# A change to a kernel

A Trainium2 kernel in raw Bass. Each change is traced through the code before it is run; then its result is given, and at the end why.

## The inputs

From the reference program:

~~~python
D_MODEL = 1024
BATCH = 1
SEQ = 256
DEPTH = 1
CHUNK = 64
N_ATTN_HEADS = 8
HEAD_DIM = 64
ATTN_WIDTH = N_ATTN_HEADS * HEAD_DIM
CONV_GROUPS = 8
CONV_WIDTH_CH = 512
CONV_K = 3
Q_BLOCK = 128
FFN_HIDDEN = int(math.ceil(8 * D_MODEL / 3 / 256) * 256)
RMS_EPS = 1e-6
_COLS = [ATTN_WIDTH, ATTN_WIDTH, ATTN_WIDTH, N_ATTN_HEADS,
         CONV_WIDTH_CH, CONV_WIDTH_CH, CONV_WIDTH_CH,
         D_MODEL, D_MODEL]
IN_COLS = sum(_COLS)
_SPLITS = list(np.cumsum(_COLS)[:-1])
MEM_LEN = 256
RET_HEADS = 4
RET_HEAD_DIM = 128
RET_WIDTH = RET_HEADS * RET_HEAD_DIM
DIFF_HEADS = 4
DIFF_HALF_DIM = 64
DIFF_V_DIM = 2 * DIFF_HALF_DIM
DIFF_WIDTH = DIFF_HEADS * DIFF_V_DIM
MIX_WIDTH = RET_WIDTH + DIFF_WIDTH
IN_COLS_2 = 4 * RET_WIDTH + 3 * DIFF_WIDTH
MEM_HEADS = 4
MEM_HEAD_DIM = D_MODEL // MEM_HEADS
D_FF = 2816
CHUNK_2 = 128
EPS = 1e-6
NEG_BIG = -1e30
_drawn_inputs = setup_inputs
def setup_inputs(seed=0):
    out = dict(first_inputs(seed))
    for name, value in second_inputs(seed + 1).items():
        if name != "x":
            out[name + "_2"] = value
    return out
def setup_inputs(seed=0):
    import zlib
    import numpy as np
    out = dict(_drawn_inputs(seed))
    spreads = {}
    factors = {'norm_ffn1_2': 8.0,
     'norm_mix_2': 4.164,
     'ret_norm_2': 8.0,
     'diff_q_norm_2': 8.0,
     'diff_k_norm_2': 8.0,
     'diff_norm_2': 64.0,
     'norm_mem_q_2': 8.0,
     'norm_mem_kv_2': 8.0,
     'mem_q_norm_2': 8.0,
     'mem_k_norm_2': 8.0,
     'norm_ffn2_2': 26.08,
     'norm_out_2': 8.384}
    for name, (base, spread) in spreads.items():
        noise = np.random.default_rng([zlib.crc32(name.encode()), seed]).standard_normal(out[name].shape)
        drawn = base * np.exp(spread * noise) if base else spread * noise
        out[name] = __import__('jax').numpy.asarray(drawn.astype(out[name].dtype))
    for name, factor in factors.items():
        out[name] = (out[name] * factor).astype(out[name].dtype)
    return out
~~~

## The kernel

This version passes the check below. Parts that the changes do not touch are left out, as marked.

~~~python
from contextlib import ExitStack
import concourse.bass as bass
from concourse import mybir
F32 = mybir.dt.float32
F32R = mybir.dt.float32r
ALU = mybir.AluOpType
ACT = mybir.ActivationFunctionType
AX = mybir.AxisListType.X
P = 128
T = 256
D = 1024
KD = D // P
HID = 2816
PAIRS = HID // (2 * P)
# ... lines 15 to 17 left out
LAM_INIT = 0.2
Q, K, V, GB, GC, HC, GATE_C, GATE_A = 0, 2, 4, 6, 8, 10, 12, 16
BR0, BR1, OUT1, MEMK = 20, 22, 24, 28
FFN = [32, 69, 128]
MEMV = 65
DQ, DK, RV, RQ, RK, DV, RG = 102, 104, 106, 108, 110, 112, 114
OUT2, MEMQ, OUTM = 116, 120, 124
CHUNKS = 161
FFN_CHUNKS = 3 * PAIRS
# ... lines 27 to 34 left out
A_TOKX, A_F, A_LOGF, A_CUM = 0, 1, 2, 3
# ... lines 36 to 44 left out
G_MIX_PRE, G_MIX_POST, G_FFN_PRE, G_FFN_POST = 0, 8, 16, 24
G_FFN1, G_MIX2, G_MEMQ, G_MEMKV, G_FFN2, G_OUT = 32, 40, 48, 56, 64, 72
CONV, RETN, DIFN, MQN, MKN, DQN, DKN, LAMQ, LAMK, BF = 80, 92, 93, 94, 96, 98, 99, 100, 101, 102
C_ID, C_ONE, C_BD, C_TRI, C_CAUSAL, C_END = 0, 128, 256, 384, 640, 896
def build(nc, a, out):
    with ExitStack() as ctx:
        def sb(name, shape, dt=F32):
            return ctx.enter_context(nc.sbuf_tensor(name, shape, dt))
        def sem(name):
            return ctx.enter_context(nc.semaphore(name))
# ... lines 55 to 57 left out
        x_T = sb("x_T", [P, KD, T])
        act_hi = sb("act_hi", [P, KD, T], F32R)
        act_lo = sb("act_lo", [P, KD, T], F32R)
        mix_hi = sb("mix_hi", [P, KD, T], F32R)
        mix_lo = sb("mix_lo", [P, KD, T], F32R)
        ffn_hi = sb("ffn_hi", [P, 2, T], F32R)
        ffn_lo = sb("ffn_lo", [P, 2, T], F32R)
        k_mem = sb("k_mem", [P, KD, T])
        v_mem = sb("v_mem", [P, 2, D])
        rs = sb("rs", [P, T])
        rs_post = sb("rs_post", [P, T])
        rs_mem = sb("rs_mem", [P, T])
        std = sb("std", [P, T])
        tok = sb("tok", [P, 2])
        tok_mem = sb("tok_mem", [P, 2])
        sq_acc = sb("sq_acc", [P, 2, T])
        sq_tmp = sb("sq_tmp", [P, 2, T])
        h_sq = sb("h_sq", [P, 2, T])
        h_std = sb("h_std", [P, 2, T])
        q_pad = sb("q_pad", [P, 2, 4, T])
        k_T = sb("k_T", [P, 4, T])
        v_tok = sb("v_tok", [P, 2, 512])
        L0 = sb("L0", [P, 8, P])
        L1 = sb("L1", [P, 8, T])
        gate = sb("gate", [P, 16, T])
        const = sb("const", [P, C_END])
# ... lines 84 to 89 stand in the diff
        logf_tok = sb("logf_tok", [P, 2, 8])
        c_tok = sb("c_tok", [P, 2, 8])
        small = sb("small", [P, 64])
        eps_t = sb("eps_t", [P, 1])
        natural = gate[:, 0:8, :].rearrange("p a b -> p (a b)").rearrange("p (t d) -> p t d", t=2)
# ... lines 95 to 98 left out
        wf_hi = mix_hi[:, 0:4, :].rearrange("p a b -> p (a b)").rearrange("p (k n) -> p k n", k=KD)
        wf_lo = mix_lo[:, 0:4, :].rearrange("p a b -> p (a b)").rearrange("p (k n) -> p k n", k=KD)
# ... lines 101 to 120 left out
        ident = const[:, C_ID:C_ID + P]
        ones = const[:, C_ONE:C_ONE + P]
        halves = const[:, C_BD:C_BD + P]
        tri = const[:, C_TRI:C_TRI + T]
        causal = const[:, C_CAUSAL:C_CAUSAL + T]
# ... lines 126 to 129 left out
        lam, lam_e, lam_p = small[:, 1:2], small[:, 2:4], small[:, 4:6]
        bank = [ctx.enter_context(nc.psum_tensor(f"bank{i}", [P, 512], F32)) for i in range(8)]
        pair = [b[:, :].rearrange("p (a t) -> p a t", a=2) for b in bank]
        quad = [b[:, :].rearrange("p (a t) -> p a t", a=4) for b in bank]
# ... lines 134 to 139 stand in the diff
        zeroed, par_turned, par_ready = sem("zeroed"), sem("par_turned"), sem("par_ready")
        x_turned, x_done = sem("x_turned"), sem("x_done")
        act_hi_done, act_lo_done = sem("act_hi_done"), sem("act_lo_done")
        sq_done, sum_done, std_done, rs_done = sem("sq_done"), sem("sum_done"), sem("std_done"), sem("rs_done")
        aux_done, aux_free = sem("aux_done"), sem("aux_free")
        hsq_done, hn_done = sem("hsq_done"), sem("hn_done")
        wf_hi_done, wf_lo_done = sem("wf_hi_done"), sem("wf_lo_done")
        fz_done, fexp_done, fln_done = sem("fz_done"), sem("fexp_done"), sem("fln_done")
        logf_done = sem("logf_done")
        lg_done, lg_free, max_done, exp_done = sem("lg_done"), sem("lg_free"), sem("max_done"), sem("exp_done")
        p_done, tp_done, tp_free, pv_done = sem("p_done"), sem("tp_done"), sem("tp_free"), sem("pv_done")
        mixhi_done, mixlo_done = sem("mixhi_done"), sem("mixlo_done")
        hc_done, z_done, y_done = sem("hc_done"), sem("z_done"), sem("y_done")
        gates_done, br_free, merged = sem("gates_done"), sem("br_free"), sem("merged")
        memt_turned, memt_done = sem("memt_turned"), sem("memt_done")
        mem_hi_done, mem_lo_done = sem("mem_hi_done"), sem("mem_lo_done")
        m_done, down_done = sem("m_done"), sem("down_done")
        silu_done, h_done = sem("silu_done"), sem("h_done")
        ffn_hi_done, ffn_lo_done = sem("ffn_hi_done"), sem("ffn_lo_done")
        lam_done, lamx_done = sem("lam_done"), sem("lamx_done")
        sc_done, at_done, ro_done, rg_done = sem("sc_done"), sem("at_done"), sem("ro_done"), sem("rg_done")
        xc_done, ro_sum = sem("xc_done"), sem("ro_sum")
        diff_done = sem("diff_done")
        dve_step, pool_step, act_step = sem("dve_step"), sem("pool_step"), sem("act_step")
# ... lines 164 to 169 stand in the diff
        @block.sync
        def _(sp):
            def slot(c):
                return c % RING
            def free(c):
                if isinstance(c, int) and c < RING:
                    return
                sp.wait_ge(lo_done, c - RING + 1)
            def whole(c, w, col, place):
                free(c)
                sp.dma_start(stage[:, place, :].rearrange("p (k n) -> p k n", k=KD),
                             w.rearrange("(k p) n -> p k n", p=P)[:, :, bass.ds(col, 2 * P)]
                             ).then_inc(landed[place], 16)
            def rows(c, w, r, n, col, width, place):
                free(c)
                sp.dma_start(stage[:, place, :].rearrange("p (k n) -> p k n", k=n),
                             w[bass.ds(r, n * P), col:col + width].rearrange("(k p) n -> p k n", p=P)
                             ).then_inc(landed[place], 16)
            def wholes(c, w, col, n):
                for i in range(n):
                    whole(c + i, w, col + 256 * i, slot(c + i))
            def feed_forward(base, w_g, g_col, w_u, u_col, w_d):
                whole(base, w_g, g_col, slot(base))
                whole(base + 1, w_u, u_col, slot(base + 1))
                with sp.Fori(0, PAIRS - 2) as t:
                    c = base + 2 + t * 3
                    whole(c, w_g, t * 256 + (g_col + 256), slot(base + 2))
                    rows(c + 1, w_d, t * 256, 2, 0, D, slot(base + 3))
                    whole(c + 2, w_u, t * 256 + (u_col + 256), slot(base + 4))
                last = base + FFN_CHUNKS - 1
                whole(last - 3, w_g, (PAIRS - 1) * 256 + g_col, slot(last - 3))
# ... lines 201 to 208 stand in the diff
            wholes(OUT1, a["w_out"][0], 0, 4)
            wholes(MEMK, a["mem_w_kv_2"][0], 0, 4)
            feed_forward(FFN[0], a["w_gate_up"][0], 0, a["w_gate_up"][0], HID, a["w_down"][0])
            wholes(MEMV, a["mem_w_kv_2"][0], D, 4)
            feed_forward(FFN[1], a["ffn1_w1_2"][0], 0, a["ffn1_w3_2"][0], 0, a["ffn1_w2_2"][0])
            for c, col in ((DQ, 2048), (DK, 2560), (RV, 1024), (RQ, 0), (RK, 512), (DV, 3072), (RG, 1536)):
                wholes(c, w_in2, col, 2)
            wholes(OUT2, a["w_out_2"][0], 0, 4)
            wholes(MEMQ, a["mem_w_q_2"][0], 0, 4)
            wholes(OUTM, a["mem_w_o_2"][0], 0, 4)
            feed_forward(FFN[2], a["ffn2_w1_2"][0], 0, a["ffn2_w3_2"][0], 0, a["ffn2_w2_2"][0])
            for j in range(2):
                sp.wait_ge(nat_done[0], j + 1)
                store(sp, 0, j)
            sp.wait_ge(stored, 64)
        @block.tensor
        def _(pe):
# ... lines 226 to 233 left out
            def up(c, hi, lo, ready=None, base=0, u=None, place=None, bank_no=None):
                u = upnum(c) if u is None else u
                place = c % RING if place is None else place
                dst = pair[UP + (u % 2 if bank_no is None else bank_no)]
                up_bank(c, u)
                wh = w_hi[:, place, :].rearrange("p (k n) -> p k n", k=KD)
                wl = w_lo[:, place, :].rearrange("p (k n) -> p k n", k=KD)
                for m in range(2):
                    for k in range(KD):
                        if m == 0 and ready is not None:
                            pe.wait_ge(ready, base + k + 1)
                        mm = three(dst[:, m, :], wh[:, k, m * P:m * P + P], wl[:, k, m * P:m * P + P],
                                   hi[:, k, :], lo[:, k, :], k == 0, k == KD - 1)
                mm.then_inc(used, 1)
# ... lines 248 to 258 left out
            def sums(n):
                pe.wait_ge(sq_done, n + 1)
                if n:
                    pe.wait_ge(std_done, n)
                pe.matmul(bank[SUM][:, 0:T], ones, sq_acc[:, 0, :], start=True, stop=False)
                pe.matmul(bank[SUM][:, 0:T], ones, sq_acc[:, 1, :], start=False, stop=True).then_inc(sum_done, 1)
# ... lines 265 to 267 left out
            def turn_rs(n, which, norm):
                pe.wait_ge(rs_done, norm + 1)
                aux(n)
                pe.transpose(bank[AUX][:, 0:P], which[:, 0:P], ident)
                pe.transpose(bank[AUX][:, P:2 * P], which[:, P:T], ident).then_inc(aux_done, 1)
# ... lines 273 to 293 left out
            def ffn_chunk(c, base, f, i, first, place):
# ... lines 295 to 300 left out
                for m in range(KD):
# ... lines 302 to 306 left out
                    if last and m % 2 and m < KD - 1:
                        mm.then_inc(down_done, 1)
                mm.then_inc(used, 1)
            def feed_forward(f, prep, norm, extra=None):
                base, u0 = FFN[f], UP_FFN[f]
                up(base, act_hi, act_lo, act_lo_done, 8 * prep)
                if extra is not None:
                    extra()
                sums(norm)
# ... lines 316 to 324 left out
                    body(t, "")
                t = PAIRS - 2
                c = base + 2 + t * 3
                up(c, act_hi, act_lo, u=u0 + 2 + t * 2, bank_no=0)
                up(c + 1, act_hi, act_lo, u=u0 + 3 + t * 2, bank_no=1)
# ... lines 330 to 353 stand in the diff
            for k in range(KD):
                mm = three(bank[AUX][:, 0:T], wf_hi[:, k, :], wf_lo[:, k, :], act_hi[:, k, :], act_lo[:, k, :],
                           k == 0, k == KD - 1)
# ... lines 357 to 363 left out
            for t in range(2):
                mm = pe.transpose(bank[AUX][:, t * P:t * P + P], logf[:, t * P:t * P + P], ident)
# ... lines 366 to 368 left out
            pe.matmul(bank[AUX][:, 0:8], tri[:, 0:P], logf_tok[:, 0, :], start=True, stop=True)
            pe.matmul(bank[AUX][:, 8:16], tri[:, P:T], logf_tok[:, 0, :], start=True, stop=False)
            pe.matmul(bank[AUX][:, 8:16], tri[:, 0:P], logf_tok[:, 1, :], start=False, stop=True)
            pe.matmul(bank[AUX][0:8, T:2 * T], logf_tok[:, 0, :], tri, start=True, stop=False)
            pe.matmul(bank[AUX][0:8, T + P:2 * T], logf_tok[:, 1, :], tri[:, 0:P],
# ... lines 374 to 512 left out
            for b in range(2):
                pe.wait_ge(ro_sum, b + 1)
                aux(A_MEAN[b])
                pe.matmul(bank[AUX][:, :], ones, ret_o[:, 2 * b:2 * b + 2, :], start=True, stop=True).then_inc(aux_done, 1)
# ... lines 517 to 585 left out
            pe.wait_ge(std_done, 9)
            for t in range(2):
                for i in range(2):
                    mm = pe.matmul(bank[SUM][:, t:t + 1], sq_acc[:, i, t * P:t * P + P], ones[:, 0:1],
# ... lines 590 to 592 left out
        def _(act):
            copy, table_exp = ACT.Copy, ACT.Exp
            def hi(c, place=None):
                place = c % RING if place is None else place
                if isinstance(c, int):
                    act.wait_ge(landed[place], 16 * (c // RING + 1))
                    if c >= RING:
                        act.wait_ge(used, c - RING + 1)
                    act.activation(w_hi[:, place, :], stage[:, place, :], copy).then_inc(hi_done, 1)
            def hi_in_loop(t, first):
                place = first % RING
# ... lines 604 to 616 stand in the diff
                act.wait_ge(sum_done, n + 1)
                if n:
                    act.wait_ge(rs_done, n)
                act.activation(std[:, :], bank[SUM][:, 0:T], ACT.Sqrt, bias=eps, scale=1.0 / D).then_inc(std_done, 1)
            def head_deviation(n, j, width, both):
# ... lines 622 to 624 left out
                to, of = (h_std[:, 0, :], bank[AUX][:, 0:T]) if both else (h_std[:, :, :], pair[AUX])
                act.activation(to, of, ACT.Sqrt, bias=eps, scale=1.0 / width).then_inc(aux_free, 1)
# ... lines 627 to 633 left out
            def feed_forward(f):
                base, u0 = FFN[f], UP_FFN[f]
# ... lines 636 to 638 left out
                def hidden_hi(t, i, after, to):
                    act.wait_ge(h_done, t + (f * PAIRS + i + 1))
                    if after is not None:
                        act.wait_ge(used, after)
                    act.activation(to, h_T, copy).then_inc(ffn_hi_done, 1)
                hidden(0, 0)
                hidden_hi(0, 0, None if f == 0 else FFN[f - 1] + FFN_CHUNKS, ffn_hi[:, :, :])
# ... lines 646 to 651 left out
                last = base + FFN_CHUNKS - 1
                hi(last - 1)
                hidden(PAIRS - 2, 1)
                hi(last)
# ... lines 656 to 699 stand in the diff
            act.wait_ge(fz_done, 1)
            act.activation(fe[0:8, :], fe[0:8, :], table_exp).then_inc(fexp_done, 1)
            act.wait_ge(fexp_done, 1)
            act.activation(fe[0:8, :], fe[0:8, :], ACT.Ln, bias=1.0).then_inc(fln_done, 1)
# ... lines 704 to 749 left out
            for i in range(4):
# ... lines 751 to 753 left out
                act.activation(act_hi[:, 2 * i:2 * i + 2, :], gate_c[:, 2 * i:2 * i + 2, :], copy).then_inc(act_hi_done, 2)
# ... lines 755 to 757 left out
            for b in range(KD):
# ... lines 759 to 761 left out
                act.activation(mix_hi[:, b, :], mem_T[:, b, :], copy,
                               scale=par[:, G_MEMKV + b:G_MEMKV + b + 1]).then_inc(mem_hi_done, 1)
            deviation(1)
            hi(29)
            hi(30)
            hi(31)
# ... lines 768 to 774 stand in the diff
            head_deviation(A_KMEM[2], H_KMEM + 2, T, True)
            head_deviation(A_KMEM[3], H_KMEM + 3, T, True)
            deviation(3)
            warm(ACT.Silu)
            hi(35)
            feed_forward(0)
            warm(ACT.Sqrt)
            hi(66)
# ... lines 783 to 789 stand in the diff
            deviation(5)
            warm(ACT.Silu)
            hi(72)
# ... lines 793 to 799 stand in the diff
            hi(106)
            for j in range(4):
                hi(107 + j)
                head_deviation(A_DIFF[j], H_DIFF + j, 64, False)
# ... lines 804 to 815 left out
            for i in range(2):
                act.wait_ge(up_free, upnum(RG + i) + 1)
# ... lines 818 to 822 left out
            for b in range(4):
                src = ret_o if b < 2 else diff_o
                act.wait_ge(y_done, 4 + b + 1)
                if b == 0:
                    act.wait_ge(used, MEMV + 4)
                i = 2 * (b % 2)
# ... lines 829 to 835 stand in the diff
            hi(124)
            hi(125)
            def mem_exps(h):
                act.wait_ge(max_done, 4 + h + 1)
                for t in range(2):
                    i = 2 * h + t
                    e = act.activation(p_mem[:, i, :], pair[ACC + h % 2][:, t, :], table_exp, bias=nmax[:, i:i + 1],
                                       scale=1.0 / 16, accum_out=psum_[:, i:i + 1])
# ... lines 844 to 865 left out
            mem_out(2)
            mem_hi(2)
            mem_out(3)
# ... lines 869 to 875 stand in the diff
            hi(131)
            feed_forward(2)
            warm(ACT.Sqrt)
            for b in range(KD):
                act.wait_ge(x_done, 24 + b // 2 + 1)
                if b in (4, 6):
                    act.activation((h_std if b == 4 else h_sq)[:, :, :], x_T[:, b:b + 2, :], ACT.Square
                                   ).then_inc(hsq_done, 1)
                act.activation(m_T[:, b, :], x_T[:, b, :], copy, scale=par[:, G_OUT + b:G_OUT + b + 1]).then_inc(res_done, 1)
            act.wait_ge(sum_done, 10)
            act.activation(tok_std, bank[SUM][:, 0:2], ACT.Sqrt, bias=eps, scale=1.0 / D).then_inc(std_done, 1)
            act.wait_ge(rs_done, 10)
            for j in range(2):
                act.wait_ge(res_turned, j + 1)
                act.activation(natural[:, 0, 512 * j:512 * j + 512], back[2 * j][:, :], copy, scale=tok[:, 0:1]
# ... lines 891 to 895 left out
        def _(dve):
            steps = [0]
            def then(ins):
                steps[0] += 1
                ins.then_inc(dve_step, 1)
                dve.wait_ge(dve_step, steps[0])
            def over(r, n=2, p=slice(0, P)):
                return r[p, None, :].to_broadcast([p.stop - p.start, n, T])
            def lo(c):
                place = c % RING
                dve.wait_ge(hi_done, c + 1)
                dve.tensor_tensor(w_lo[:, place, :], stage[:, place, :], w_hi[:, place, :].bitcast(F32),
                                  ALU.subtract).then_inc(lo_done, 1)
            def lo_in_loop(t, first):
                place = first % RING
# ... lines 911 to 920 stand in the diff
                dve.wait_ge(std_done, n + 1)
                dve.reciprocal(to[:, :], std[:, :]).then_inc(rs_done, 1)
                dve.wait_ge(rs_done, n + 1)
# ... lines 924 to 928 left out
            def scaled_tok(c, to, r):
                src = result(c)
                dve.tensor_scalar(to[0], src[:, 0, :], r[:, 0:1], None, ALU.mult)
                dve.tensor_scalar(to[1], src[:, 1, :], r[:, 1:2], None, ALU.mult).then_inc(up_free, 1)
            def keep_tok(n, to):
                dve.wait_ge(aux_done, n + 1)
                dve.tensor_copy(to[:, :], bank[AUX][:, 0:2 * P:P]).then_inc(aux_free, 1)
                dve.wait_ge(aux_free, n + 1)
            def head_norm(n, j, both, apply):
                dve.wait_ge(aux_free, n + 1)
                r = h_std[:, 0, :] if both else h_std[:, :, :]
                then(dve.reciprocal(r, r))
# ... lines 941 to 950 left out
            def read_scores(g, first):
# ... lines 952 to 955 left out
                for i in range(2):
                    m = 2 * b + i
                    src = pair[ACC + b][:, i, 0:nk]
                    if first == 0:
                        ins = dve.scalar_tensor_tensor(L[:, m, :], src, c_tok[:, qt, m:m + 1],
                                                       causal[:, T - nk:T], ALU.add, ALU.add)
                    else:
                        ins = dve.scalar_tensor_tensor(L[:, m, :], src, 0.125, alibi[:, b, T - nk:T],
# ... lines 964 to 966 left out
            def feed_forward(f):
                base, u0 = FFN[f], UP_FFN[f]
                def gate_part(t, i):
                    dve.wait_ge(used, t * 3 + (base + (2 + 3 * (i - 1) if i else 0) + 1))
                    dve.tensor_tensor(g_s, pair[UP], over(rs), ALU.mult).then_inc(up_free, 1)
                def up_part(t, i, chunk, to=ffn_lo[:, :, :], of=ffn_hi[:, :, :]):
                    n = f * PAIRS + i + 1
                    dve.wait_ge(used, t * 3 + (chunk + 1))
                    dve.tensor_tensor(u_s, pair[UP + 1], over(rs), ALU.mult).then_inc(up_free, 1)
# ... lines 976 to 979 left out
                    dve.tensor_tensor(to, h_T, of.bitcast(F32), ALU.subtract).then_inc(ffn_lo_done, 1)
# ... lines 981 to 988 left out
                last = base + FFN_CHUNKS - 1
# ... lines 990 to 995 left out
            def down_ready(f, p):
                if p < 3:
                    dve.wait_ge(down_done, 3 * f + p + 1)
                else:
                    dve.wait_ge(used, FFN[f] + FFN_CHUNKS)
                return pair[ACC + p]
            def post_pair(p, col, count):
                for b in (2 * p, 2 * p + 1):
                    ins = dve.scalar_tensor_tensor(m_T[:, b, :], m_T[:, b, :], par[:, col + b:col + b + 1],
                                                   rs_post[:, :], ALU.mult, ALU.mult)
                then(ins)
# ... lines 1007 to 1036 stand in the diff
                dve.scalar_tensor_tensor(q_pad[0:64, 0, b:b + 2, :], src[0:64, :, :], 0.125, over(rs, p=slice(0, 64)),
                                         ALU.mult, ALU.mult)
# ... lines 1039 to 1048 stand in the diff
            dve.wait_ge(aux_done, A_F + 1)
            dve.tensor_tensor(fz[0:8, :], bank[AUX][0:8, 0:T], rs[0:8, :], ALU.mult).then_inc(aux_free, 1)
            dve.wait_ge(aux_free, A_F + 1)
            then(dve.tensor_scalar(fz[0:8, :], fz[0:8, :], par[0:8, BF:BF + 1], None, ALU.add))
# ... lines 1053 to 1058 left out
            dve.scalar_tensor_tensor(logf[0:8, :], fz[0:8, :], 0.0, fe[0:8, :], ALU.min, ALU.subtract).then_inc(logf_done, 1)
            scaled(GB, gb_T[:, 0:2, :], rs)
            lo(9)
            scaled(GB + 1, gb_T[:, 2:4, :], rs)
            lo(10)
            dve.wait_ge(aux_done, A_LOGF + 1)
            dve.tensor_copy(logf_tok[:, :, :], pair[AUX].rearrange("p a t -> p (a t)")[:, 0:2 * P].rearrange(
                "p (t q) -> p t q", t=2)[:, :, 0:8]).then_inc(aux_free, 1)
            scaled(GC, z_T[:, 0:2, 2:T + 2], rs)
            lo(11)
            dve.wait_ge(aux_done, A_CUM + 1)
            dve.tensor_copy(c_tok[:, :, :].rearrange("p a b -> p (a b)"), bank[AUX][:, 0:16])
            dve.tensor_scalar(negc[0:8, :], bank[AUX][0:8, T:2 * T], -1.0, None, ALU.mult).then_inc(aux_free, 1)
# ... lines 1072 to 1127 left out
            for b in range(4):
                dve.wait_ge(mixhi_done, 4 + b + 1)
                for p, i in ((slice(0, 64), 0), (slice(64, P), 1)):
                    ins = dve.tensor_tensor(mix_lo[p, 4 + b, :], pair[ACC + b][p, i, :], mix_hi[p, 4 + b, :].bitcast(F32),
# ... lines 1132 to 1136 left out
            for j in range(2):
                dve.wait_ge(used, BR0 + j + 1)
                dve.wait_ge(gates_done, 2 * j + 2)
                for i in range(2):
                    g = gate_c[:, 4 * j + 2 * i:4 * j + 2 * i + 2, :]
                    ins = dve.tensor_tensor(g, pair[ACC + 2 * j + i], g, ALU.mult)
                ins.then_inc(br_free, 1)
                lo(23 + j)
            for j in range(2):
                dve.wait_ge(used, BR1 + j + 1)
                dve.wait_ge(gates_done, 4 + 2 * j + 2)
                for i in range(2):
                    g = gate_a[:, 4 * j + 2 * i:4 * j + 2 * i + 2, :]
                    ins = dve.tensor_tensor(g, pair[ACC + 2 * j + i], g, ALU.mult)
                ins.then_inc(br_free, 1)
                dve.wait_ge(br_free, 3 + j)
                for i in range(2):
                    s = slice(4 * j + 2 * i, 4 * j + 2 * i + 2)
                    dve.tensor_tensor(gate_c[:, s, :], gate_c[:, s, :], gate_a[:, s, :], ALU.add).then_inc(merged, 1)
                for i in range(2):
                    s = slice(4 * j + 2 * i, 4 * j + 2 * i + 2)
                    dve.wait_ge(act_hi_done, 8 + 4 * j + 2 * i + 2)
                    dve.tensor_tensor(act_lo[:, s, :], gate_c[:, s, :], act_hi[:, s, :].bitcast(F32), ALU.subtract
                                      ).then_inc(act_lo_done, 2)
                lo(25 + j)
            def out1(p):
                dve.tensor_copy(m_T[:, 2 * p:2 * p + 2, :], result(OUT1 + p)).then_inc(up_free, 1)
# ... lines 1164 to 1171 left out
            for b in range(KD):
                dve.wait_ge(mem_hi_done, b + 1)
                dve.scalar_tensor_tensor(mix_lo[:, b, :], mem_T[:, b, :], par[:, G_MEMKV + b:G_MEMKV + b + 1],
                                         mix_hi[:, b, :].bitcast(F32), ALU.mult, ALU.subtract).then_inc(mem_lo_done, 1)
# ... lines 1176 to 1182 left out
            def key(j):
                def apply(r):
                    for i in range(2):
                        ins = dve.scalar_tensor_tensor(k_mem[:, 2 * j + i, :], raw_k[:, 2 * j + i, :],
                                                       par[:, MKN + i:MKN + i + 1], r, ALU.mult, ALU.mult)
# ... lines 1188 to 1192 left out
            for p in range(2):
                post_pair(p, G_MIX_POST, 4)
            key_raw(1)
            lo(32)
# ... lines 1197 to 1205 stand in the diff
            key_raw(3)
            lo(34)
            key(2)
            key(3)
            factor(3, rs)
# ... lines 1211 to 1214 left out
            for p in range(4):
                src = down_ready(0, p)
                dve.tensor_copy(m_T[:, 2 * p:2 * p + 2, :], src).then_inc(m_done, 1)
# ... lines 1218 to 1220 left out
            factor(4, rs_post)
            for p in range(2):
                post_pair(p, G_FFN_POST, 8)
            memory_values(1)
# ... lines 1225 to 1233 stand in the diff
            lo(71)
            factor(5, rs)
            lo(72)
            feed_forward(1)
            def half_residual(f, count):
                for p in range(4):
                    src = down_ready(f, p)
                    xs = x_T[:, 2 * p:2 * p + 2, :]
                    dve.scalar_tensor_tensor(xs, src, 0.5, xs, ALU.mult, ALU.add).then_inc(x_done, 1)
# ... lines 1243 to 1249 stand in the diff
            def diff_raw(j):
                scaled(DQ + j, raw[:, 2 * j:2 * j + 2, :], rs)
            def diff_qk(j):
                def apply(r):
                    s = slice(2 * (j % 2), 2 * (j % 2) + 2)
                    src = raw[:, 2 * j:2 * j + 2, :]
                    if j >= 2:
                        return dve.scalar_tensor_tensor(k_T[:, s, :], src, par[:, DKN:DKN + 1], r, ALU.mult, ALU.mult)
                    for p, i in ((slice(0, 64), 0), (slice(64, P), 1)):
                        ins = dve.scalar_tensor_tensor(q_pad[p, i, s, :], src[p], par[p, DQN:DQN + 1], r[p],
# ... lines 1260 to 1265 left out
            dve.wait_ge(zeroed, 11)
# ... lines 1267 to 1292 left out
            def difference(tile, L, nk):
# ... lines 1294 to 1297 left out
                dve.tensor_tensor(L[:, 0:8:2, 0:nk], L[:, 0:8:2, 0:nk], L[:, 1:8:2, 0:nk], ALU.add).then_inc(p_done, 1)
# ... lines 1299 to 1320 left out
            for b in range(2):
                o = ret_o[:, 2 * b:2 * b + 2, :]
                dve.wait_ge(aux_done, A_MEAN[b] + 1)
                dve.scalar_tensor_tensor(o, pair[AUX], -1.0 / P, o, ALU.mult, ALU.add).then_inc(aux_free, 1)
# ... lines 1325 to 1333 left out
            for b in range(2):
                o = diff_o[:, 2 * b:2 * b + 2, :]
                head_norm(A_DOUT[b], H_DOUT + b, False, lambda r: dve.scalar_tensor_tensor(
                    o, o, par[:, DIFN:DIFN + 1], r, ALU.mult, ALU.mult))
# ... lines 1338 to 1340 left out
            for b in range(4):
                i = 2 * (b % 2)
                src = (ret_o if b < 2 else diff_o)[:, i:i + 2, :]
                dve.wait_ge(mixhi_done, 8 + 2 * b + 2)
                dve.tensor_tensor(mix_lo[:, 2 * b:2 * b + 2, :], src, mix_hi[:, 2 * b:2 * b + 2, :].bitcast(F32), ALU.subtract
                                  ).then_inc(mixlo_done, 2)
            def residual(c, p, count):
                xs = x_T[:, 2 * p:2 * p + 2, :]
                dve.tensor_tensor(xs, result(c), xs, ALU.add).then_inc(x_done, 1)
                dve.wait_ge(x_done, count + p + 1)
                dve.sem_inc(up_free, 1)
# ... lines 1352 to 1358 stand in the diff
            def mem_raw(j):
                scaled(MEMQ + j, raw[:, 2 * j:2 * j + 2, :], rs)
            def mem_query(j):
                def apply(r):
                    for i in range(2):
                        ins = dve.scalar_tensor_tensor(mem_T[:, 2 * j + i, :], raw[:, 2 * j + i, :],
                                                       par[:, MQN + i:MQN + i + 1], r, ALU.mult, ALU.mult)
                    return ins
                head_norm(A_QMEM[j], H_QMEM + j, True, apply)
            def mem_max(h):
                dve.wait_ge(lg_done, 16 + h + 1)
                then(dve.tensor_reduce(nmax[:, 2 * h:2 * h + 2], pair[ACC + h % 2], AX, ALU.max, negate=True))
                dve.tensor_scalar(nmax[:, 2 * h:2 * h + 2], nmax[:, 2 * h:2 * h + 2], 1.0 / 16, None, ALU.mult
                                  ).then_inc(max_done, 1)
            def mem_normal(h):
                dve.wait_ge(exp_done, 4 + h + 1)
                s = slice(2 * h, 2 * h + 2)
                then(dve.reciprocal(prec[:, s], psum_[:, s]))
# ... lines 1377 to 1404 left out
            mem_normal(3)
            mem_lo(3)
            for j in range(4):
# ... lines 1408 to 1414 stand in the diff
            feed_forward(2)
            half_residual(2, 24)
            for i, squares in enumerate((h_std, h_sq)):
                dve.wait_ge(sq_done, 10 + i)
                dve.wait_ge(hsq_done, 17 + i)
                dve.tensor_tensor(sq_acc[:, :, :], sq_acc[:, :, :], squares[:, :, :], ALU.add).then_inc(sq_done, 1)
            dve.wait_ge(std_done, 10)
            dve.reciprocal(tok[:, :], tok_std).then_inc(rs_done, 1)
            dve.wait_ge(rs_done, 10)
            for j in range(2):
                dve.wait_ge(res_turned, j + 1)
                dve.tensor_scalar(natural[:, 1, 512 * j:512 * j + 512], back[2 * j + 1][:, :], tok[:, 1:2], None, ALU.mult
                                  ).then_inc(nat_done[1], 1)
        @block.gpsimd
        def _(pool):
            steps = [0]
            def then(ins):
                steps[0] += 1
                ins.then_inc(pool_step, 1)
                pool.wait_ge(pool_step, steps[0])
            def squares(n, src, ready, base, pairs=4):
                for p in range(pairs):
# ... lines 1437 to 1444 left out
                    ins = pool.tensor_tensor(sq_acc[:, :, :], sq_acc[:, :, :], sq_tmp[:, :, :], ALU.add)
# ... lines 1446 to 1449 left out
            def head_squares(src, before):
                if before is not None:
                    pool.wait_ge(aux_done, before + 1)
                pool.tensor_tensor(h_sq[:, :, :], src, src, ALU.mult).then_inc(hsq_done, 1)
            pool.memset(par_rows[:, :], 0.0).then_inc(zeroed, 1)
            pool.memset(small[:, :], 0.0).then_inc(zeroed, 1)
            pool.memset(wf_hi.bitcast(F32), 0.0).then_inc(zeroed, 1)
            pool.memset(wf_lo.bitcast(F32), 0.0).then_inc(zeroed, 1)
            pool.memset(q_pad[:, :, :, :], 0.0).then_inc(zeroed, 1)
            pool.memset(logf[:, :], 0.0).then_inc(zeroed, 1)
            pool.memset(negc[:, :], 0.0).then_inc(zeroed, 1)
            pool.memset(z_T[:, :, 0:2], 0.0).then_inc(zeroed, 1)
            pool.memset(eps_t[:, :], EPS).then_inc(zeroed, 1)
            pool.memset(fe[:, :], 0.0).then_inc(zeroed, 1)
# ... lines 1464 to 1479 left out
            pool.memset(q_pad[:, :, :, :], 0.0).then_inc(zeroed, 1)
# ... lines 1481 to 1491 left out
            for j in range(4):
                pool.wait_ge(up_free, upnum(MEMQ + j) + 1)
# ... lines 1494 to 1525 left out
~~~

## The check

Each version is built for the chip and then run in the instruction-level simulator with its race detector on. The run must end, and the outputs must be finite and agree with the reference within bounds. A version can fail by a data race, a semaphore race, a deadlock, NaN or inf, wrong values, a read of memory that it has not written, or a refusal by the build. The simulator fills memory that was never written with NaN and refuses most reads of bytes that still belong to an earlier tile.

## Change 1, to the kernel above

~~~diff
--- before.py
+++ after.py
@@ -84,6 +84,7 @@
         table = sb("table", [P, 8, T])
         par_rows = sb("par_rows", [P, P])
         par = sb("par", [P, P])
+        first_gain = sb("first_gain", [P, KD])
         wf = sb("wf", [P, KD, 8])
         forget = sb("forget", [P, 4, T])
         fz, fe, logf, negc = (forget[:, i, :] for i in range(4))
@@ -134,6 +135,7 @@
         UP, SUM, AUX, ACC = 0, 2, 3, 4
         back = [bank[i] for i in (0, 1, 3, 4)]
         x_landed, const_landed, par_landed = sem("x_landed"), sem("const_landed"), sem("par_landed")
+        gain_landed = sem("gain_landed")
         wf_landed, mem_landed, table_landed = sem("wf_landed"), sem("mem_landed"), sem("table_landed")
         landed = [sem(f"landed{i}") for i in range(RING)]
         hi_done, lo_done, used, up_free = sem("hi_done"), sem("lo_done"), sem("used"), sem("up_free")
@@ -164,6 +166,27 @@
         res_done, res_turned, nat_done, stored = sem("res_done"), sem("res_turned"), [sem(f"nat_done{i}") for i in range(2)], sem("stored")
         block = ctx.enter_context(nc.Block())
         w_in, w_in2 = a["w_in"][0], a["w_in_2"][0]
+        def parameters(engine):
+            engine.wait_ge(zeroed, 1)
+            def rows(r, n, src, cols=P, at=0):
+                engine.dma_start(par_rows[r:r + n, at:at + cols], src).then_inc(par_landed, 16)
+            for r, name in ((G_MIX_PRE, "norm_mix_pre"), (G_MIX_POST, "norm_mix_post"), (G_FFN_PRE, "norm_ffn_pre"),
+                            (G_FFN_POST, "norm_ffn_post"), (G_FFN1, "norm_ffn1_2"), (G_MIX2, "norm_mix_2"),
+                            (G_MEMQ, "norm_mem_q_2"), (G_MEMKV, "norm_mem_kv_2"), (G_FFN2, "norm_ffn2_2"),
+                            (G_OUT, "norm_out_2")):
+                rows(r, KD, a[name][0].rearrange("(k p) -> k p", p=P))
+            rows(CONV, 12, a["conv_w"][0].rearrange("j (b p) -> (j b) p", p=P))
+            rows(RETN, 1, a["ret_norm_2"])
+            rows(DIFN, 1, a["diff_norm_2"])
+            rows(MQN, 2, a["mem_q_norm_2"][0].rearrange("(k p) -> k p", p=P))
+            rows(MKN, 2, a["mem_k_norm_2"][0].rearrange("(k p) -> k p", p=P))
+            for r, name in ((DQN, "diff_q_norm_2"), (DKN, "diff_k_norm_2")):
+                rows(r, 1, a[name], 64, 0)
+                rows(r, 1, a[name], 64, 64)
+            for r, at, name in ((LAMQ, 0, "lambda_q1_2"), (LAMQ, 64, "lambda_q2_2"),
+                                (LAMK, 0, "lambda_k1_2"), (LAMK, 64, "lambda_k2_2")):
+                rows(r, 1, a[name], 64, at)
+            rows(BF, 1, a["b_f"], 8, 0)
         def store(engine, t, j):
             cols = slice(512 * j, 512 * j + 512)
             engine.dma_start(out[0, P * t:P * t + P, cols], natural[:, t, cols]).then_inc(stored, 16)
@@ -201,8 +224,11 @@
                 whole(last - 2, w_u, (PAIRS - 1) * 256 + u_col, slot(last - 2))
                 for i in range(2):
                     rows(last - 1 + i, w_d, (PAIRS - 2 + i) * 256, 2, 0, D, slot(last - 1 + i))
-            sp.dma_start(natural, a["x"][0].rearrange("(t p) d -> p t d", p=P)).then_inc(x_landed, 16)
-            wholes(Q, w_in, 0, 6)
+            for t in range(2):
+                sp.dma_start(natural[:, t, :], a["x"][0, t * P:t * P + P, :]).then_inc(x_landed, 16)
+            wholes(Q, w_in, 0, 3)
+            parameters(sp)
+            wholes(K + 1, w_in, 256 * 3, 3)
             wholes(GB, w_in, 1544, 14)
             for i in range(4):
                 rows(BR0 + i, a["w_branch"][0, i // 2], 0, 4, 512 * (i % 2), 512, slot(BR0 + i))
@@ -330,24 +356,24 @@
                 ffn_chunk(c + 2, base, f, t, "", (c + 2) % RING)
                 ffn_chunk(base + FFN_CHUNKS - 1, base, f, PAIRS - 1, "last", (base + FFN_CHUNKS - 1) % RING)
             pe.wait_ge(const_landed, 16)
-            pe.wait_ge(zeroed, 1)
-            pe.wait_ge(par_landed, 16 * 24)
-            pe.transpose(bank[SUM][:, 0:P], par_rows[:, :], ident).then_inc(par_turned, 1)
-            pe.wait_ge(x_landed, 16)
+            pe.wait_ge(x_landed, 32)
             for b in range(4):
                 for m in range(2):
                     for t in range(2):
                         d0 = (2 * b + m) * P
                         mm = pe.transpose(pair[ACC + b][:, m, t * P:t * P + P], natural[:, t, d0:d0 + P], ident)
                 mm.then_inc(x_turned, 1)
+            up(Q, act_hi, act_lo, act_lo_done, 0)
+            pe.wait_ge(const_landed, 32)
+            sums(0)
+            up(Q + 1, act_hi, act_lo)
+            pe.wait_ge(par_landed, 16 * 24)
+            pe.wait_ge(std_done, 1)
+            pe.transpose(bank[SUM][:, 0:P], par_rows[:, :], ident).then_inc(par_turned, 1)
+            up(K, act_hi, act_lo)
+            turn_rs(A_TOKX, rs, 0)
             pe.wait_ge(par_ready, 2)
             pe.matmul(bank[SUM][:, 0:2], ones, lam_p, start=True, stop=True).then_inc(lam_done, 1)
-            pe.wait_ge(lamx_done, 1)
-            up(Q, act_hi, act_lo, act_lo_done, 0)
-            up(Q + 1, act_hi, act_lo)
-            sums(0)
-            up(K, act_hi, act_lo)
-            turn_rs(A_TOKX, rs, 0)
             up(K + 1, act_hi, act_lo)
             pe.wait_ge(wf_lo_done, 1)
             aux(A_F)
@@ -604,13 +630,13 @@
                 act.wait_ge(landed[place], t * 16 + 16 * (first // RING + 1))
                 act.wait_ge(used, t * 3 + (first - RING + 1))
                 act.activation(w_hi[:, place, :], stage[:, place, :], copy).then_inc(hi_done, 1)
-            def gained(col, pairs_done, after):
+            def gained(gains, col, pairs_done, after):
                 for b in range(KD):
                     act.wait_ge(x_done, pairs_done + b // 2 + 1)
                     if b == 0 and after:
                         act.wait_ge(used, after)
                     act.activation(act_hi[:, b, :], x_T[:, b, :], copy,
-                                   scale=par[:, col + b:col + b + 1]).then_inc(act_hi_done, 1)
+                                   scale=gains[:, col + b:col + b + 1]).then_inc(act_hi_done, 1)
             def warm(function):
                 act.activation(small[:, 6:7], eps, function)
             def deviation(n):
@@ -656,44 +682,27 @@
                 hidden_hi(PAIRS - 2, 1, last - 1, act_hi[:, 0:2, :])
                 if last + 1 < CHUNKS:
                     hi(last + 1)
-            act.dma_start(const[:, :], a["consts"][:, 0:C_END]).then_inc(const_landed, 16)
-            act.wait_ge(zeroed, 1)
-            def rows(r, n, src, cols=P, at=0):
-                act.dma_start(par_rows[r:r + n, at:at + cols], src).then_inc(par_landed, 16)
-            for r, name in ((G_MIX_PRE, "norm_mix_pre"), (G_MIX_POST, "norm_mix_post"), (G_FFN_PRE, "norm_ffn_pre"),
-                            (G_FFN_POST, "norm_ffn_post"), (G_FFN1, "norm_ffn1_2"), (G_MIX2, "norm_mix_2"),
-                            (G_MEMQ, "norm_mem_q_2"), (G_MEMKV, "norm_mem_kv_2"), (G_FFN2, "norm_ffn2_2"),
-                            (G_OUT, "norm_out_2")):
-                rows(r, KD, a[name][0].rearrange("(k p) -> k p", p=P))
-            rows(CONV, 12, a["conv_w"][0].rearrange("j (b p) -> (j b) p", p=P))
-            rows(RETN, 1, a["ret_norm_2"])
-            rows(DIFN, 1, a["diff_norm_2"])
-            rows(MQN, 2, a["mem_q_norm_2"][0].rearrange("(k p) -> k p", p=P))
-            rows(MKN, 2, a["mem_k_norm_2"][0].rearrange("(k p) -> k p", p=P))
-            for r, name in ((DQN, "diff_q_norm_2"), (DKN, "diff_k_norm_2")):
-                rows(r, 1, a[name], 64, 0)
-                rows(r, 1, a[name], 64, 64)
-            for r, at, name in ((LAMQ, 0, "lambda_q1_2"), (LAMQ, 64, "lambda_q2_2"),
-                                (LAMK, 0, "lambda_k1_2"), (LAMK, 64, "lambda_k2_2")):
-                rows(r, 1, a[name], 64, at)
-            rows(BF, 1, a["b_f"], 8, 0)
+            act.dma_start(ident, a["consts"][:, C_ID:C_ID + P]).then_inc(const_landed, 16)
+            act.dma_start(first_gain[:, :], a["norm_mix_pre"][0].rearrange("(k p) -> p k", p=P)).then_inc(gain_landed, 16)
+            act.dma_start(const[:, P:C_END], a["consts"][:, P:C_END]).then_inc(const_landed, 16)
             act.dma_start(wf[:, :, :], a["w_in"][0].rearrange("(k p) n -> p k n", p=P)[:, :, 1536:1544]
                           ).then_inc(wf_landed, 16)
             act.dma_start(sel, a["consts"][:, C_END:C_END + 1024].rearrange("p (h m) -> p h m", h=8)
                           ).then_inc(table_landed, 16)
             hi(0)
+            act.wait_ge(gain_landed, 16)
+            gained(first_gain, 0, 0, 0)
             hi(1)
-            act.wait_ge(par_ready, 1)
+            act.wait_ge(wf_landed, 16)
             act.wait_ge(zeroed, 10)
-            gained(G_MIX_PRE, 0, 0)
-            act.wait_ge(wf_landed, 16)
             act.activation(wf_hi[:, :, 0:8], wf[:, :, :], copy).then_inc(wf_hi_done, 1)
+            warm(ACT.Sqrt)
+            hi(2)
+            deviation(0)
+            hi(3)
+            hi(4)
             act.wait_ge(lam_done, 1)
             act.activation(lam_e, bank[SUM][:, 0:2], table_exp).then_inc(lamx_done, 1)
-            hi(2)
-            hi(3)
-            deviation(0)
-            hi(4)
             hi(5)
             hi(6)
             hi(7)
@@ -768,7 +777,7 @@
             deviation(2)
             hi(32)
             head_deviation(A_KMEM[0], H_KMEM, T, True)
-            gained(G_FFN_PRE, 4, OUT1 + 4)
+            gained(par, G_FFN_PRE, 4, OUT1 + 4)
             hi(33)
             head_deviation(A_KMEM[1], H_KMEM + 1, T, True)
             hi(34)
@@ -783,7 +792,7 @@
             hi(67)
             deviation(4)
             hi(68)
-            gained(G_FFN1, 8, FFN[0] + FFN_CHUNKS)
+            gained(par, G_FFN1, 8, FFN[0] + FFN_CHUNKS)
             hi(69)
             hi(70)
             hi(71)
@@ -793,7 +802,7 @@
             feed_forward(1)
             hi(103)
             warm(ACT.Sqrt)
-            gained(G_MIX2, 12, FFN[1] + FFN_CHUNKS)
+            gained(par, G_MIX2, 12, FFN[1] + FFN_CHUNKS)
             hi(104)
             hi(105)
             deviation(6)
@@ -829,7 +838,7 @@
                 act.activation(mix_hi[:, 2 * b:2 * b + 2, :], src[:, i:i + 2, :], copy).then_inc(mixhi_done, 2)
             for c in range(118, 122):
                 hi(c)
-            gained(G_MEMQ, 16, RG + 2)
+            gained(par, G_MEMQ, 16, RG + 2)
             hi(122)
             hi(123)
             deviation(7)
@@ -869,7 +878,7 @@
             mem_hi(3)
             for c in range(127, 130):
                 hi(c)
-            gained(G_FFN2, 20, MEMQ + 4)
+            gained(par, G_FFN2, 20, MEMQ + 4)
             hi(130)
             deviation(8)
             warm(ACT.Silu)
@@ -911,10 +920,10 @@
                 dve.wait_ge(hi_done, t * 3 + (first + 1))
                 dve.tensor_tensor(w_lo[:, place, :], stage[:, place, :], w_hi[:, place, :].bitcast(F32),
                                   ALU.subtract).then_inc(lo_done, 1)
-            def gained(col, prep, blocks=range(KD)):
+            def gained(gains, col, prep, blocks=range(KD)):
                 for b in blocks:
                     dve.wait_ge(act_hi_done, 8 * prep + b + 1)
-                    dve.scalar_tensor_tensor(act_lo[:, b, :], x_T[:, b, :], par[:, col + b:col + b + 1],
+                    dve.scalar_tensor_tensor(act_lo[:, b, :], x_T[:, b, :], gains[:, col + b:col + b + 1],
                                              act_hi[:, b, :].bitcast(F32), ALU.mult, ALU.subtract
                                              ).then_inc(act_lo_done, 1)
             def factor(n, to):
@@ -1007,30 +1016,18 @@
                 dve.tensor_tensor(x_T[:, 2 * p:2 * p + 2, :], x_T[:, 2 * p:2 * p + 2, :], m_T[:, 2 * p:2 * p + 2, :],
                                   ALU.add).then_inc(x_done, 1)
                 dve.wait_ge(x_done, count + p + 1)
-            dve.wait_ge(par_turned, 1)
-            dve.tensor_copy(par[:, :], bank[SUM][:, 0:P]).then_inc(par_ready, 1)
-            dve.wait_ge(par_ready, 1)
-            dve.wait_ge(zeroed, 2)
-            dve.tensor_tensor(lam_p[0:64, 0:1], par[0:64, LAMQ:LAMQ + 1], par[0:64, LAMK:LAMK + 1], ALU.mult)
-            dve.tensor_tensor(lam_p[64:P, 1:2], par[64:P, LAMQ:LAMQ + 1], par[64:P, LAMK:LAMK + 1], ALU.mult
-                              ).then_inc(par_ready, 1)
             for b in range(4):
                 dve.wait_ge(x_turned, b + 1)
                 dve.tensor_copy(x_T[:, 2 * b:2 * b + 2, :], pair[ACC + b]).then_inc(x_done, 1)
             dve.wait_ge(x_done, 4)
             lo(0)
+            gained(first_gain, 0, 0)
             lo(1)
-            gained(G_MIX_PRE, 0)
             dve.wait_ge(wf_hi_done, 1)
             dve.wait_ge(zeroed, 10)
             dve.tensor_tensor(wf_lo[:, :, 0:8], wf[:, :, :], wf_hi[:, :, 0:8].bitcast(F32), ALU.subtract
                               ).then_inc(wf_lo_done, 1)
-            dve.wait_ge(lamx_done, 1)
-            then(dve.tensor_tensor(lam, lam_e[:, 1:2], lam_e[:, 0:1], ALU.subtract))
-            then(dve.tensor_scalar(lam, lam, -LAM_INIT, None, ALU.add))
-            then(dve.tensor_scalar(par[:, DIFN:DIFN + 1], par[:, DIFN:DIFN + 1], 1.0 - LAM_INIT, None, ALU.mult))
             lo(2)
-            lo(3)
             factor(0, rs)
             def query(c):
                 src, b = result(c), 2 * (c - Q)
@@ -1039,10 +1036,21 @@
                 dve.scalar_tensor_tensor(q_pad[64:P, 1, b:b + 2, :], src[64:P, :, :], 0.125, over(rs, p=slice(64, P)),
                                          ALU.mult, ALU.mult).then_inc(up_free, 1)
             query(Q)
+            lo(3)
             query(Q + 1)
+            dve.wait_ge(par_turned, 1)
+            dve.tensor_copy(par[:, :], bank[SUM][:, 0:P]).then_inc(par_ready, 1)
+            dve.wait_ge(par_ready, 1)
+            dve.tensor_tensor(lam_p[0:64, 0:1], par[0:64, LAMQ:LAMQ + 1], par[0:64, LAMK:LAMK + 1], ALU.mult)
+            dve.tensor_tensor(lam_p[64:P, 1:2], par[64:P, LAMQ:LAMQ + 1], par[64:P, LAMK:LAMK + 1], ALU.mult
+                              ).then_inc(par_ready, 1)
             lo(4)
             scaled(K, k_T[:, 0:2, :], rs)
             lo(5)
+            dve.wait_ge(lamx_done, 1)
+            then(dve.tensor_tensor(lam, lam_e[:, 1:2], lam_e[:, 0:1], ALU.subtract))
+            then(dve.tensor_scalar(lam, lam, -LAM_INIT, None, ALU.add))
+            then(dve.tensor_scalar(par[:, DIFN:DIFN + 1], par[:, DIFN:DIFN + 1], 1.0 - LAM_INIT, None, ALU.mult))
             keep_tok(A_TOKX, tok)
             scaled(K + 1, k_T[:, 2:4, :], rs)
             lo(6)
@@ -1197,9 +1205,9 @@
             for p in range(2, 4):
                 post_pair(p, G_MIX_POST, 4)
             key(0)
-            gained(G_FFN_PRE, 2, range(0, 4))
+            gained(par, G_FFN_PRE, 2, range(0, 4))
             key_raw(2)
-            gained(G_FFN_PRE, 2, range(4, 8))
+            gained(par, G_FFN_PRE, 2, range(4, 8))
             lo(33)
             key(1)
             keep_tok(A_TOKM, tok_mem)
@@ -1225,9 +1233,9 @@
             lo(68)
             for p in range(2, 4):
                 post_pair(p, G_FFN_POST, 8)
-            gained(G_FFN1, 3, range(0, 4))
+            gained(par, G_FFN1, 3, range(0, 4))
             memory_values(2)
-            gained(G_FFN1, 3, range(4, 8))
+            gained(par, G_FFN1, 3, range(4, 8))
             lo(69)
             lo(70)
             memory_values(3)
@@ -1243,7 +1251,7 @@
                     dve.wait_ge(x_done, count + p + 1)
             lo(103)
             half_residual(1, 12)
-            gained(G_MIX2, 4)
+            gained(par, G_MIX2, 4)
             lo(104)
             lo(105)
             factor(6, rs)
@@ -1352,7 +1360,7 @@
             for j in range(4):
                 lo(118 + j)
                 residual(OUT2 + j, j, 16)
-            gained(G_MEMQ, 5)
+            gained(par, G_MEMQ, 5)
             lo(122)
             lo(123)
             factor(7, rs)
@@ -1408,7 +1416,7 @@
                 if j < 3:
                     lo(127 + j)
                 residual(OUTM + j, j, 20)
-            gained(G_FFN2, 6)
+            gained(par, G_FFN2, 6)
             lo(130)
             factor(8, rs)
             lo(131)
~~~

### Trace

1. The diff, hunk by hunk.
 - New SBUF tensor `first_gain` [P, 8] F32 and new semaphore `gain_landed`.
 - `parameters(engine)` now holds the 24 `par_rows` DMAs, moved from the activation queue.
 - SP: `x` loads as two DMAs on `x_landed`. Chunks 0-2 come first, then `parameters(sp)`, then chunks 3-5.
 - PE: the order becomes x transposes, `up(Q)`, `sums(0)`, `up(Q + 1)`, the `par_rows` transpose into bank SUM, `up(K)`, `turn_rs`, the lambda matmul. The waits on `zeroed` and `lamx_done` go. `const_landed` is waited at 16, then at 32.
 - ACT: `gained` takes a gains tensor. The constants load as two DMAs on `const_landed`, with `first_gain` between them. The start is reordered and a `warm(ACT.Sqrt)` is added.
 - DVE: `gained` takes a gains tensor. The `par` copy and the lambda work move after `query(Q + 1)`.
 - The other hunks only pass `par` to `gained`.

2. Space and operands. `first_gain` adds 32 bytes per partition, which is small. As the `scale=` of an activation and the scalar of `scalar_tensor_tensor`, `gains[:, b:b + 1]` is a [P, 1] operand in SBUF, the same form as the `par` column. The DMA source `"(k p) -> p k"` has a last step of 128 elements. The Trainium skill, in DMA: Bandwidth & Descriptors, says a strided last dimension lowers to one descriptor per element: here 1024 descriptors, about 64 per engine, far under 65,535. It is slow but legal there. Whether the builder wants a special permission for it is not shown.

3. Does `first_gain` arrive before its readers? ACT does `act.wait_ge(gain_landed, 16)` before `gained(first_gain, 0, 0, 0)`, and one DMA alone increments that semaphore. DVE reads it after `dve.wait_ge(act_hi_done, 8 * prep + b + 1)`, which is raised by ACT activations behind that wait. Both readers are ordered.

4. `x_landed`: two DMAs give 32 in all, and PE waits `pe.wait_ge(x_landed, 32)`. The full sum is needed, so no mixture of partial completions can meet it. `natural[:, 0, :]` and `natural[:, 1, :]` are both whole at that point.

5. `par_landed`: ten names, conv, two norms, MQN, MKN, four half rows, four lambda rows and BF give 10+1+2+2+4+4+1 = 24. PE waits `16 * 24`, the full sum. The removed `pe.wait_ge(zeroed, 1)` is covered because SP waits `zeroed` 1 before issuing these DMAs and PE waits for their completion.

6. `const_landed`. ACT issues
 `act.dma_start(ident, ...).then_inc(const_landed, 16)`, then `first_gain`, then
 `act.dma_start(const[:, P:C_END], ...).then_inc(const_landed, 16)`.
 No wait stands between them, so both are in flight together. PE does `pe.wait_ge(const_landed, 16)`, then `pe.wait_ge(x_landed, 32)`, then `pe.transpose(..., natural[:, t, d0:d0 + P], ident)`. Must the value 16 come from the `ident` DMA? Each has 128 partitions, so each runs on 16 engines and each engine posts +1. The same page of the Trainium skill says that data descriptors and completion are not FIFO per issuing engine, and that two in-flight DMAs sharing one semaphore let an early-count wait pass before the first has fully landed.
 For example, 15 increments from the first DMA and 1 from the second reach 16 while one engine's eight partitions of `ident` are still missing. A strongly ordered increment orders earlier writes of its own engine only, so the fast engines' second increments say nothing of the slow engine. The old code had one DMA and a wait of 16, the full sum.
 Does anything else cover it? `x_landed` is another queue's DMA and says nothing about `ident`. The later `const_landed` 32 comes after the x transposes. So the wait at 16 can be met by different increments, and the first transposes may read `ident` before it is written.

7. The wait at 32 stands before `sums(0)`, which reads `ones`. It needs both DMAs in full. Later readers of `tri` and `causal` come behind PE's progress past this wait: `c_tok` follows matmuls with `tri`, so the DVE use of `causal` is behind them.

8. Bank SUM. `sums(0)` writes it; `deviation(0)` reads it and raises `std_done` 1; PE waits `std_done` 1 before the `par_rows` transpose. DVE copies after `par_turned`, and `par_ready` reaches 2 only after that copy; PE waits 2 before the lambda matmul. ACT reads after `lam_done`. Does the removed PE wait on `lamx_done` leave the next SUM write free? The exponential stands on ACT before `hi(5)`, and PE's chunk 5 needs `lo_done` 6, which needs `hi_done` 6. ACT is strict FIFO, so `hi(5)` finishes after that read. `sums(1)` belongs to a much later place. This bank is ordered.

9. `zeroed`. DVE's `zeroed` 2 wait for `small` is gone, but `dve.wait_ge(zeroed, 10)` stands before `wf_lo`, ahead of the `lam_p` writes. On ACT, `eps` (ninth memset) is first read by `warm(ACT.Sqrt)`, after `act.wait_ge(zeroed, 10)`. Covered.

10. Reads of `par` without the removed ACT wait. ACT's first shown `par` scale is in the memory block, far after `lam_done`, which PE raises after `par_ready` 2. DVE reads `par` after its own `par_ready` wait. Some of Pool's lines are left out.

11. Deadlock. `slot(base + 2)` with a step of 3 implies RING = 3. ACT: `hi(3)` needs `used` 1, `hi(4)` `used` 2, the exponential `lam_done`, `hi(5)` `used` 3. PE reaches `used` 2 before the `par_rows` transpose and `used` 3 at `up(K)`, whose bank needs `up_free` 1 from `query(Q)`. DVE: `lo(2)`, `factor(0)` on `std_done` 1, `query(Q)`, `lo(3)` on `hi_done` 4, `query(Q + 1)`, `par` copy, `lo(4)`, K on `used` 3, `lo(5)`.
 Then `hi(5)` needs `lam_done`, which needs `par_ready` 2 and `turn_rs` on `rs_done` 1; all precede `lo(5)` on DVE. SP's chunk 3 waits `lo_done` 1 and the parameters wait only `zeroed` 1. `keep_tok` raises `aux_free` before PE needs it at `aux(A_F)`. No cycle appears.

12. Weighing. The one fault is the shared `const_landed`, waited at the partial value 16 while two DMAs of 16 are in flight. It is there in the text whatever the timing, and a checker of semaphore waits would report it as a wait that different increments can meet; the unordered read of `ident` is its consequence. The rest traces clean, with the strided load of `first_gain` a small build risk. If the simulator treats one queue's completions as ordered, the version would pass. The forecast is a semaphore race.

Verdict before the run: it fails with a semaphore race (chance of passing: 27 in 100).

### Result

The version was refused by the build.

~~~text
ValueError: Your last dimension for in_norm_mix_pre ap.ap=[[1, 128], [128, 8]] isn't contiguous! This results in O(n) DMAs for 1 element each. Fix or silence with `dma_start(..., allow_slow_non_contiguous=True)` or `with nc.allow_non_contiguous_dma(reason=...)`, which add [1, 1] padding
  line 1531, in kernel: build(nc, args, out)
  line 618, in build: @block.scalar
  line 686, in _: act.dma_start(first_gain[:, :], a["norm_mix_pre"][0].rearrange("(k p) -> p k", p=P)).then_inc(gain_landed, 16)
~~~

## Trying a fix

The message prints the source pattern `[[1, 128], [128, 8]]`: 128 partition entries one element apart, then 8 entries 128 apart. It comes from the `first_gain` load, where `"(k p) -> p k"` makes `k` the last dimension, so each run is one element. Step 2 left this permission open. The other loads that change 1 prints keep a contiguous last dimension. A repair must bring the gains in as 8 rows of 128 and turn them on chip; silencing the message would keep the single-element runs. `par` is unused until the later copy from bank SUM, so its first 8 rows can hold them. Step 6's fault stands too: PE's wait for 16 on `const_landed` can be met by two DMAs. `ident` and the rows should share `gain_landed`, waited at the full 32.

~~~diff
--- before.py
+++ after.py
@@ -136,5 +136,5 @@
         back = [bank[i] for i in (0, 1, 3, 4)]
         x_landed, const_landed, par_landed = sem("x_landed"), sem("const_landed"), sem("par_landed")
-        gain_landed = sem("gain_landed")
+        gain_landed, gain_turned, gain_ready = sem("gain_landed"), sem("gain_turned"), sem("gain_ready")
         wf_landed, mem_landed, table_landed = sem("wf_landed"), sem("mem_landed"), sem("table_landed")
         landed = [sem(f"landed{i}") for i in range(RING)]
@@ -356,5 +356,6 @@
                 ffn_chunk(c + 2, base, f, t, "", (c + 2) % RING)
                 ffn_chunk(base + FFN_CHUNKS - 1, base, f, PAIRS - 1, "last", (base + FFN_CHUNKS - 1) % RING)
-            pe.wait_ge(const_landed, 16)
+            pe.wait_ge(gain_landed, 32)
+            pe.matmul(bank[SUM][:, 0:KD], par[0:KD, :], ident[0:KD, 0:KD], start=True, stop=True).then_inc(gain_turned, 1)
             pe.wait_ge(x_landed, 32)
             for b in range(4):
@@ -365,5 +366,5 @@
                 mm.then_inc(x_turned, 1)
             up(Q, act_hi, act_lo, act_lo_done, 0)
-            pe.wait_ge(const_landed, 32)
+            pe.wait_ge(const_landed, 16)
             sums(0)
             up(Q + 1, act_hi, act_lo)
@@ -683,6 +684,6 @@
                 if last + 1 < CHUNKS:
                     hi(last + 1)
-            act.dma_start(ident, a["consts"][:, C_ID:C_ID + P]).then_inc(const_landed, 16)
-            act.dma_start(first_gain[:, :], a["norm_mix_pre"][0].rearrange("(k p) -> p k", p=P)).then_inc(gain_landed, 16)
+            act.dma_start(ident, a["consts"][:, C_ID:C_ID + P]).then_inc(gain_landed, 16)
+            act.dma_start(par[0:KD, :], a["norm_mix_pre"][0].rearrange("(k p) -> k p", p=P)).then_inc(gain_landed, 16)
             act.dma_start(const[:, P:C_END], a["consts"][:, P:C_END]).then_inc(const_landed, 16)
             act.dma_start(wf[:, :, :], a["w_in"][0].rearrange("(k p) n -> p k n", p=P)[:, :, 1536:1544]
@@ -691,5 +692,5 @@
                           ).then_inc(table_landed, 16)
             hi(0)
-            act.wait_ge(gain_landed, 16)
+            act.wait_ge(gain_ready, 1)
             gained(first_gain, 0, 0, 0)
             hi(1)
@@ -1017,4 +1018,6 @@
                                   ALU.add).then_inc(x_done, 1)
                 dve.wait_ge(x_done, count + p + 1)
+            dve.wait_ge(gain_turned, 1)
+            dve.tensor_copy(first_gain[:, :], bank[SUM][:, 0:KD]).then_inc(gain_ready, 1)
             for b in range(4):
                 dve.wait_ge(x_turned, b + 1)
~~~

The new load has runs of 128 elements, and both early DMAs must finish before PE passes 32. The product with an 8 by 8 identity gives [P, 8]; `gain_ready` orders its copy before ACT, and `act_lo_done` orders that copy before `sums(0)` reuses SUM. DVE overwrites `par` only after `gain_turned`. The contraction over 8 partitions is a new form, and left-out readers of `par` or `const` remain a risk, but a pass is likelier. Chance of passing: 77 in 100.

The patched version passed the check.

The run confirms that the build accepts the row load and that the check passes; the patched version was not run on a chip. The patch cures the fault. Rows were not the only repair that the build would take, as the word "must" above suggests: the message itself names a permission for the strided load, which would keep the single-element runs. The shared `gain_landed` was not tested alone, so the run does not show that it was needed. PE's x transposes now also wait for the gain rows, an overlap given up; a separate semaphore, with the product after those transposes and DVE's gain copy after its x copies, would keep it. That `par` is unused until its copy and that the contraction is "a new form" rest partly on left-out lines.

## Why change 1 failed

The deciding rule comes from the message: in raw Bass, as here, the builder refuses a DMA pattern whose last dimension is strided unless the call or a surrounding context permits it. Before the change, `norm_mix_pre` went into rows of `par_rows` from a contiguous source and became columns only through PE's transpose and DVE's copy into `par`. That detour kept the strided access out of the DMA.

On a chip. The build refuses this version, so no program exists and nothing reaches a chip.

The trace in hindsight. Step 2 stopped short, and step 12 went wrong. Step 2 worked out the strided step and the 1024 descriptors, then wrote "It is slow but legal there" and left the builder's permission open; step 12 kept it only as "a small build risk". Step 12 also called the shared `const_landed` "The one fault" and held that the version would pass if one queue's completions were ordered; the refused load makes both false. Every other gain load printed, in `parameters`, fills rows of `par_rows` from a source whose last dimension is contiguous, and the new line carries no permission argument. That contrast was visible before the run.

Step 6 forecast a race on `const_landed`, two DMAs of 16 with a wait at 16. The build stopped earlier, so no run tested it. The DMA page supports the worry. The patched version does not have it: `ident` and the gain rows share `gain_landed`, waited at the full 32, and `const_landed` is waited at 16 with one DMA.

In step 11, RING = 3 holds, but not from the step alone: `slot(base + 2)` with a step of 3 leaves RING 1 or 3, and the wait `t * 16` on `landed[place]`, one DMA per turn for a place, settles it at 3. The step's finding that there is no deadlock was not tested on the failing version; the patched version, which keeps most of that order, ran to its end.

To carry over. When a change to a raw Bass kernel adds a DMA, write out its source pattern's last [step, count]; a step above 1 with a count above 1 and no explicit permission is refused by this builder, before any ordering fault can show.
